# A change to a kernel

A Trainium2 kernel in raw Bass. Each change is traced through the code before it is run; then its result is given, and at the end why.

## The inputs

From the reference program:

~~~python
D_MODEL = 1024
BATCH = 1
SEQ = 2048
DEPTH = 1
DEC_BATCH = 8
DEC_SEQ = 16
PAST_LEN = 1024
CHUNK = 64
Q_BLOCK = 128
HD = 64
FOX_HEADS = 8
FOX_WIDTH = FOX_HEADS * HD
DIFF_HEADS = 4
DIFF_WIDTH = DIFF_HEADS * 2 * HD
N_BUCKETS = 32
MAX_DISTANCE = 128
NORM_EPS = 1e-6
SCALE = HD ** -0.5
NEG_INF = -1e30
_SIZES = (FOX_WIDTH, FOX_WIDTH, FOX_WIDTH, FOX_WIDTH, FOX_HEADS,
          DIFF_WIDTH, DIFF_WIDTH, DIFF_WIDTH, DIFF_WIDTH, D_MODEL, D_MODEL)
IN_WIDTH = sum(_SIZES)
SPLIT_POINTS = tuple(sum(_SIZES[:i + 1]) for i in range(len(_SIZES) - 1))
kernel_name = "fox_diffattn_gated_hybrid_stream_step"
_drawn_inputs = setup_inputs
def setup_inputs(seed: int = 0) -> dict:
    key = jax.random.key(seed)
    ks = jax.random.split(key, 24)
    nrm = lambda k, shape, s=1.0: jax.random.normal(k, shape, jnp.float32) * s
    return {
        "x_prompt": nrm(ks[0], (BATCH, SEQ, D_MODEL)),
        "x_sample": nrm(ks[1], (DEC_BATCH, DEC_SEQ, D_MODEL)),
        "cache_fox_k": nrm(ks[2], (DEPTH, DEC_BATCH, PAST_LEN, FOX_HEADS, HD)),
        "cache_fox_v": nrm(ks[3], (DEPTH, DEC_BATCH, PAST_LEN, FOX_HEADS, HD)),
        "cache_fox_logf": jax.nn.log_sigmoid(3.0 + nrm(ks[4], (DEPTH, DEC_BATCH, PAST_LEN, FOX_HEADS))),
        "cache_diff_k": nrm(ks[5], (DEPTH, DEC_BATCH, PAST_LEN, DIFF_HEADS, 2, HD)),
        "cache_diff_v": nrm(ks[6], (DEPTH, DEC_BATCH, PAST_LEN, DIFF_HEADS, 2 * HD)),
        "norm_in_g": 1.0 + nrm(ks[7], (DEPTH, D_MODEL), 0.05),
        "w_in": nrm(ks[8], (DEPTH, D_MODEL, IN_WIDTH), D_MODEL ** -0.5),
        "b_forget": 3.0 + nrm(ks[9], (DEPTH, FOX_HEADS), 0.5),
        "lambda_q1": nrm(ks[10], (DEPTH, HD), 0.1),
        "lambda_k1": nrm(ks[11], (DEPTH, HD), 0.1),
        "lambda_q2": nrm(ks[12], (DEPTH, HD), 0.1),
        "lambda_k2": nrm(ks[13], (DEPTH, HD), 0.1),
        "subln_g": 1.0 + nrm(ks[14], (DEPTH, 2 * HD), 0.05),
        "w_up_fox": nrm(ks[15], (DEPTH, FOX_WIDTH, D_MODEL), FOX_WIDTH ** -0.5),
        "w_up_diff": nrm(ks[16], (DEPTH, DIFF_WIDTH, D_MODEL), DIFF_WIDTH ** -0.5),
        "w_o": nrm(ks[17], (DEPTH, D_MODEL, D_MODEL), D_MODEL ** -0.5),
        "rel_bias": nrm(ks[18], (N_BUCKETS, DIFF_HEADS), 0.5),
        "final_norm_g": 1.0 + nrm(ks[19], (D_MODEL,), 0.05),
    }
def setup_inputs(seed=0):
    import zlib
    import numpy as np
    out = dict(_drawn_inputs(seed))
    spreads = {}
    factors = {'cache_fox_logf': 4.818, 'lambda_q1': 8.0, 'lambda_q2': 3.144, 'subln_g': 4.587}
    for name, (base, spread) in spreads.items():
        noise = np.random.default_rng([zlib.crc32(name.encode()), seed]).standard_normal(out[name].shape)
        drawn = base * np.exp(spread * noise) if base else spread * noise
        out[name] = __import__('jax').numpy.asarray(drawn.astype(out[name].dtype))
    for name, factor in factors.items():
        out[name] = (out[name] * factor).astype(out[name].dtype)
    return out
~~~

## The kernel

This version passes the check below. Parts that the changes do not touch are left out, as marked.

~~~python
import collections
import itertools
import math
from contextlib import ExitStack
import numpy as np
import concourse.bass as bass
from concourse import mybir
F32 = mybir.dt.float32
F32R = mybir.dt.float32r
BF16 = mybir.dt.bfloat16
ALU = mybir.AluOpType
ACT = mybir.ActivationFunctionType
AX = mybir.AxisListType
D_MODEL, SEQ, DEC_BATCH, DEC_SEQ, PAST = 1024, 2048, 8, 16, 1024
HD, FOX_HEADS, DIFF_HEADS = 64, 8, 4
# ... lines 16 to 20 left out
P = 128
# ... lines 22 to 30 left out
class Scope:
    def __init__(self, nc, ctx, prefix, keep):
        self.nc, self.ctx, self.prefix, self.keep = nc, ctx, prefix, keep
    def sb(self, name, shape, dt=F32):
        return self.ctx.enter_context(self.nc.sbuf_tensor(self.prefix + name, shape, dt))
    def ps(self, name, shape, dt=F32):
        return self.ctx.enter_context(self.nc.psum_tensor(self.prefix + name, shape, dt))
    def sem(self, name):
        sem = self.nc.alloc_semaphore(name=self.prefix + name)
# ... lines 40 to 42 left out
PASS_COLS = [1024, 1152]
# ... lines 44 to 47 left out
COLUMNS = [("f", COL["fl"], 0)] + qkv("qkv", PAIRS[0])
# ... lines 49 to 51 left out
NT = len(COLUMNS)
NG = 2 * NT
def project(nc, d, keep, link):
    s = Scope(nc, None, "p_", keep)
    KT, KEYS, SEQS = KEY_TILES_S, PAST + DEC_SEQ, 4
    with ExitStack() as first:
# ... lines 58 to 63 left out
        add = r_.sb("add", [P, KEYS])
# ... lines 65 to 88 left out
    with ExitStack() as space:
# ... lines 90 to 97 left out
        ev = s.sb("ev", [P, 2, PASS_COLS[1]])
        ev_hi, ev_lo = s.sb("ev_hi", [P, PASS_COLS[1]], F32R), s.sb("ev_lo", [P, PASS_COLS[1]], F32R)
        rows = s.sb("rows", [P, PASS_COLS[1]])
        stat = s.sb("stat", [P, 4, TILES])
        ms, root, rstd = stat[:, 0], stat[:, 1], stat[:, 2]
        eps, bias, one = stat[:, 3, 0:1], stat[0:FOX_HEADS, 3, 1:2], stat[0:P, 3, 2:3]
        lf_rows = s.sb("lf_rows", [P, PASS_PROMPT[1], FOX_HEADS])
        with ExitStack() as first:
# ... lines 106 to 115 left out
            wide = t_.sb("wide", [P, 2, DIFF_HEADS, REL])
            band = t_.sb("band", [P, 2, DIFF_HEADS, BAND])
# ... lines 118 to 135 left out
    f_act, f_dve, lf_out, lf_stored = s.sem("f_act"), s.sem("f_dve"), s.sem("lf_out"), s.sem("lf_stored")
# ... lines 137 to 271 left out
    def unit(n):
# ... lines 273 to 279 left out
        return sum(2 if unit(i)[2] else 3 for i in range(n))
# ... lines 281 to 289 left out
        at = t if p == 0 else t - 8
# ... lines 291 to 293 left out
    def store_rows(sp, g, made, done):
        kind, p, ft = kind_of(g), pass_of(g), COLUMNS[g % NT][2]
        name, n_p = ("diff_" if ft >= 4 else "fox_") + kind, PASS_PROMPT[p] * P
        for i in range(4):
            part, col = slice(32 * i, 32 * i + 32), ft % 4 * P + 32 * i
# ... lines 299 to 303 left out
    def sync(sp):
        for ev_ in EVENTS:
# ... lines 306 to 323 left out
            elif what == "LW":
# ... lines 325 to 327 left out
                col = COLUMNS[g % NT][1]
# ... lines 329 to 386 left out
                        skew = bass.AP(d["wide"].tensor, (y * DIFF_HEADS + h) * P * REL + P - 1 + y, [[REL - 1, P], [1, BAND]])
# ... lines 388 to 432 left out
            elif what == "U":
# ... lines 434 to 452 left out
                for b in range(SEQS):
                    for m in range(2):
# ... lines 455 to 457 left out
                        else:
                            row = (g * SEQS + b) * FOX_HEADS + ft * 2 + m
# ... lines 460 to 503 left out
        at, n = chunks(g)[c]
# ... lines 505 to 543 left out
    def scalar(act):
        nc.scalar.preload_act_table_set("sqrt_and_friends")
        act.wait_ge(eps_set, 2)
        for ev_ in EVENTS:
# ... lines 548 to 554 left out
            elif what == "N":
# ... lines 556 to 559 left out
                nc.scalar.activation(xn[:, t % 2, :], x[:, t % 3, :], ACT.Square, scale=D_MODEL ** -0.5,
                                     accum_out=ms[:, t:t + 1]).then_inc(squared, 1)
                act.wait_ge(squared, t + 1)
                nc.scalar.activation(root[:, t:t + 1], ms[:, t:t + 1], ACT.Sqrt, bias=eps).then_inc(rooted, 1)
            elif what == "H":
                t, half = ev_[1:]
                n = turn_at[ev_]
                p, cols = h_cols(t)
# ... lines 568 to 596 left out
            elif what == "Q":
# ... lines 598 to 602 left out
                nc.scalar.activation(by_half(e_s[:, 0:PAST]), by_bank(tab[:, 0:PAST]), ACT.Exp, bias=s_stat[:, 0:1],
                                     accum_out=s_stat[:, 1:2])
                nc.scalar.activation(e_s[:, PAST:KEYS], tab[:, PAST:KEYS], ACT.Exp, bias=s_stat[:, 0:1],
                                     accum_out=s_stat[:, 3:4]).then_inc(weighed, 1)
# ... lines 607 to 609 left out
    def vector(dve):
# ... lines 611 to 614 left out
        for ev_ in EVENTS:
# ... lines 616 to 632 left out
            elif what == "H":
                t, half = ev_[1:]
                n = turn_at[ev_]
                p, cols = h_cols(t)
                dve.wait_ge(h_hi_out, 2 * t + half + 1)
                ks = slice(4 * half, 4 * half + 4)
# ... lines 639 to 697 left out
            elif what == "UL":
                dve.wait_ge(set_made, 3)
                dve.wait_ge(sel_in, 16 * 5)
                for i in range(2):
                    nc.vector.tensor_tensor_reduce(out=lam_prod[:, i, :], in0=lam_in[:, 2 * i, :], in1=lam_in[:, 2 * i + 1, :],
                                                   scale=1.0, scalar=0.0, op0=ALU.mult, op1=ALU.add,
                                                   accum_out=coef[:, i:i + 1]).then_inc(set_made, 1)
# ... lines 705 to 773 left out
    def tensor(pe):
# ... lines 775 to 780 left out
        for ev_ in EVENTS:
# ... lines 782 to 790 left out
            elif what == "M":
# ... lines 792 to 801 left out
                for k in range(DK):
                    hi, lo = w_hi[g % 2][:, k, :], w_lo[g % 2][:, k, :]
# ... lines 804 to 845 left out
            elif what == "E":
# ... lines 847 to 850 left out
                if h < 2:
                    for t in range(4):
                        kt = h * 4 + t
# ... lines 854 to 897 left out
MERGE_EVEN = 5
MERGE_LAST = TOKENS - MERGE_EVEN * MERGE_N
N_DIFF = 4
STAGED = 8
def merge(nc, d, keep, link):
    s = Scope(nc, None, "e_", keep)
    N = MERGE_N
# ... lines 905 to 913 left out
    with ExitStack() as space:
# ... lines 915 to 924 left out
        s.sb("space", [P, 2 * P])
# ... lines 926 to 928 left out
        cols = s.sb("cols", [P, 16])
# ... lines 930 to 951 left out
    width = lambda c: N if c < MERGE_EVEN else MERGE_LAST
# ... lines 953 to 1064 left out
    def sync(sp, events):
        att = link["attention"]
        for ev_ in events:
# ... lines 1068 to 1071 left out
            elif what == "LW":
# ... lines 1073 to 1076 left out
                name, row = ("w_up_fox", k) if k < 4 else ("w_up_diff", k - 4)
# ... lines 1078 to 1143 left out
    def scalar(act, events):
        for ev_ in events:
# ... lines 1146 to 1186 left out
            elif what == "RA":
# ... lines 1188 to 1192 left out
                nc.scalar.activation(banks_of[tt][h][:], x[:, r % 2, h * 512:h * 512 + 512], ACT.Square, scale=D_MODEL ** -0.5,
                                     accum_out=row_col(r, h)).then_inc(squared, 1)
# ... lines 1195 to 1202 left out
    def vector(dve, events):
        for ev_ in events:
# ... lines 1205 to 1267 left out
            elif what == "RB":
                r = row_at[ev_[1:]]
                dve.wait_ge(squared, 2 * r + 2)
                nc.vector.tensor_scalar(row_col(r, 2), row_col(r, 0), row_col(r, 1), EPS, ALU.add, ALU.add).then_inc(row_step, 1)
            elif what == "RC":
# ... lines 1273 to 1276 left out
                nc.vector.tensor_scalar(nt, row_col(r, 2), inv, inv, ALU.mult, ALU.mult).then_inc(row_step, 1)
                dve.wait_ge(row_step, 4 * r + 2)
                nc.vector.tensor_scalar(nt, nt, -0.5, 1.5, ALU.mult, ALU.add).then_inc(row_step, 1)
                dve.wait_ge(row_step, 4 * r + 3)
                nc.vector.tensor_scalar(inv, inv, nt, None, ALU.mult).then_inc(row_step, 1)
                dve.wait_ge(row_step, 4 * r + 4)
                nc.vector.scalar_tensor_tensor(x[:, r % 2, :], x[:, r % 2, :], inv, gain[:], ALU.mult,
                                               ALU.mult).then_inc(out_made, 1)
    def tensor(pe, events):
        for ev_ in events:
            what = ev_[0]
            if what == "MN":
# ... lines 1289 to 1296 left out
                nc.tensor.matmul(mean[k % 2][:, 0:width(c)], ones[:], sq[:, k % 2, 0:width(c)], start=True, stop=True).then_inc(mean_made, 1)
            elif what == "U":
# ... lines 1299 to 1307 left out
                for side in range(2):
                    for k in range(4):
# ... lines 1310 to 1312 left out
                        col = slice(dt % 4 * P, dt % 4 * P + P)
                        hi, lo = up_hi[dt // 4][:, ft, col], up_lo[dt // 4][:, ft, col]
# ... lines 1315 to 1319 left out
            elif what == "O":
# ... lines 1321 to 1328 left out
                for k in range(DK):
                    if tt == 0 and h == 0:
                        pe.wait_ge(m_lo_made, c * 8 + k + 1)
                    hi, lo = m_hi[:, k, tt * P:(tt + 1) * P], m_lo[:, k, tt * P:(tt + 1) * P]
# ... lines 1333 to 1340 left out
BAND = 2 * P
REL = 3 * P
# ... lines 1343 to 1354 left out
QUERIES = 4 * P
BLOCKS = SEQ // QUERIES
CHUNK_KEYS = 1024
def prompt_attention(nc, d, keep, link):
    s = Scope(nc, None, "a_", keep)
    MAPS = 2
    FT = 8
    pair_of = lambda f: f // 2 + 4 * (f % 2)
    ROW_C = HD + 2
    E_SLOTS, W_SLOTS = 6, 3
    with ExitStack() as space:
        s.ctx = space
        maps = [[[s.sb(f"{n}_0{m}", [P, SEQ], F32R) for m in range(MAPS)] for n in ("q1", "k1", "q2", "k2")]]
    yield
    with ExitStack() as space:
        s.ctx = space
        with ExitStack() as small:
# ... lines 1372 to 1379 stand in the diff
            lam_in, lam = s.sb("lam_in", [P, 4, HD]), s.sb("lam", [P, 8])
            causal = s.sb("causal", [P, 1, P], BF16)
            v = [s.sb("v0", [P, PROMPT_TILES, P])]
            link["v0"] = v[0]
            run = s.sb("run", [P, 2, MAPS, QUERIES])
# ... lines 1385 to 1391 stand in the diff
        w = s.sb("w", [P, W_SLOTS, QUERIES])
        o = s.sb("o", [P, 2, QUERIES])
        v.append(s.sb("v1", [P, PROMPT_TILES, P]))
        band = s.sb("band", [P, 2, BAND])
        s.sb("space_b", [P, BAND])
        sa = [s.ps(f"sa{i}", [P, CHUNK_KEYS]) for i in range(2)]
        cT = s.ps("cT", [P, 512])
        op = s.ps("op", [P, QUERIES])
        sb_ = [s.ps(f"sb{m}", [P, QUERIES]) for m in range(MAPS)]
    yield
    maps_in = [[s.sem(f"maps_in{f}{m}") for m in range(MAPS)] for f in range(2)]
    side_in, v_in = ([s.sem(f"{n}{f}") for f in range(2)] for n in ("side_in", "v_in"))
    const_in, const_set = s.sem("const_in"), s.sem("const_set")
    ones_set, causal_set = [s.sem(f"ones_set{f}") for f in range(2)], s.sem("causal_set")
    a_scored, a_maxed, a_summed = s.sem("a_scored"), s.sem("a_maxed"), s.sem("a_summed")
    f_dve, f_act, c_turned = s.sem("f_dve"), s.sem("f_act"), s.sem("c_turned")
    c_in = [s.sem(f"c_in{i}") for i in range(2)]
    b_scored, e_made, w_made, multiplied = (s.sem(n) for n in ("b_scored", "e_made", "w_made", "multiplied"))
    a_biased, b_biased = s.sem("a_biased"), s.sem("b_biased")
# ... lines 1411 to 1413 left out
    o_made = s.sem("o_made")
    stored = [s.sem(f"stored{i}") for i in range(2)]
    NB = FT * BLOCKS
    A_UNITS = []
    B_UNITS = []
# ... lines 1419 to 1424 stand in the diff
        B_UNITS += [(b, kt) for kt in range(4 * Q + 4)]
    NA, NU = len(A_UNITS), len(B_UNITS)
    NUF = NU // FT
    is_diff = lambda b: b // BLOCKS % 2 == 1
    n_sums = list(itertools.accumulate([0] + [is_diff(a[0]) for a in A_UNITS]))
    n_added = list(itertools.accumulate([0] + [not is_diff(b) and kt > 0 for b, kt in B_UNITS]))
    n_total = list(itertools.accumulate([0] + [not is_diff(b) for b in range(NB)]))
# ... lines 1432 to 1448 stand in the diff
    n_band = list(itertools.accumulate([0] + [in_band(b, kt) for b, kt in B_UNITS]))
    dve_at, act_at = {}, {}
    for b in range(NB):
        for step in ((["min", "gap", "scale", "add"] if is_diff(b) else ["min"]) if two(b) else []) + ["const", "hi", "lo"]:
            dve_at[b, step] = len(dve_at) + 1
        for step in ((["exp"] if two(b) else []) + ["ln"] if is_diff(b) else []):
            act_at[b, step] = len(act_at) + 1
    def side_total(f):
# ... lines 1457 to 1463 stand in the diff
        head = [[] for _ in range(HEAD_FIRST + HEAD_SLOTS)]
        head[0] += [("I", 0)]
        for n in range(6 * MAPS):
            head[1 + n] += [("LM", 0, n // 6, n % 6)]
        head[4] += [("LS", 0)]
        head[6 * MAPS - 1] += [("I", 2)]
        head[6 * MAPS + 1] += [("LV", 0)]
# ... lines 1471 to 1476 left out
        for n in range(HEAD_SLOTS):
            two_ = [2 * n, 2 * n + 1]
            head[HEAD_FIRST + n] += [("A", a) for a in two_]
            head[HEAD_FIRST + n] += [("X", a) for a in two_ if a + 1 < 2 * HEAD_SLOTS]
            if finish:
                close(head[HEAD_FIRST + n], finish.pop(0))
            b = A_UNITS[two_[1]][0]
# ... lines 1484 to 1486 left out
        def pass_a(until):
            nonlocal done
            while done < until:
                b = A_UNITS[done][0]
# ... lines 1491 to 1494 left out
                if done > a_first[b]:
                    out.append(("X", done - 1))
# ... lines 1497 to 1518 left out
        for u in range(NU):
            b, kt = B_UNITS[u]
# ... lines 1521 to 1532 left out
            if u >= 2 and is_diff(B_UNITS[u - 2][0]):
# ... lines 1534 to 1539 left out
            if b // BLOCKS == FT - 1:
                out += [("MERGE", ev) for ev in link["merge"]["early"].get(u - b_first[NB - BLOCKS], [])]
# ... lines 1542 to 1555 left out
                bank_before[ev_] = latest["sum"]
            latest["turn"] = ev_[1]
    def valid(u):
        b, kt = B_UNITS[u]
        return slice(max(0, kt - 4 * (b % BLOCKS)) * P, QUERIES)
    def banks(width):
# ... lines 1562 to 1567 stand in the diff
            return sa[a % 2][:, 0:width]
        return sa[a % 2][:].rearrange("p (b n) -> p b n", b=2)[:, :, 0:width // 2]
    def sync(sp, events):
        def load_side(f):
            z = f % 2
            if f % 2:
                for layout in range(2):
                    sp.dma_start(band[:, layout, :], d["band"][layout, f // 2]).then_inc(side_in[z], 16)
            else:
                if f == 0:
                    sp.wait_ge(ones_set[0], 4)
                for m in range(MAPS):
                    sp.dma_start(k2[z][m][HD:HD + 2, :].bitcast(F32), d["nck"][f + m]).then_inc(side_in[z], 16)
# ... lines 1581 to 1588 stand in the diff
            vsrc, col = d["diff_v_p"] if f % 2 else d["fox_v_p"], f // 2
            if f >= 2:
                sp.wait_ge(multiplied, (f - 1) * NUF)
            sp.dma_start(v[z][:], vsrc.rearrange("(t p) n -> p t n", p=P)
                         [:, :, col * P:(col + 1) * P]).then_inc(v_in[z], 16)
        def load(f):
            load_side(f)
            for m in range(MAPS):
# ... lines 1597 to 1599 left out
        for ev in events:
            if ev == ("I", 0):
                sp.dma_start(ident[:], d["ident"]).then_inc(const_in, 16)
                for n, name in enumerate(("lambda_q1", "lambda_k1", "lambda_q2", "lambda_k2")):
                    sp.dma_start(lam_in[:, n, :], d[name].to_broadcast([P, HD])).then_inc(const_in, 16)
# ... lines 1605 to 1614 left out
            elif ev[0] == "L" and ev[2] == 0:
                f = ev[1]
                sp.wait_ge(b_scored, (f - 1) * 2 * NUF)
                load(f)
            elif ev[0] == "O":
                b = ev[1]
                f, Q = b // BLOCKS, b % BLOCKS
                if is_diff(b):
# ... lines 1623 to 1625 left out
                sp.dma_start(d["oT"][pair_of(f), :, Q * QUERIES:(Q + 1) * QUERIES], o[:, b % 2, :]).then_inc(stored[b % 2], 16)
    def gpsimd(pool, events):
        for ev in events:
            if ev == ("I", 0):
                for m in range(MAPS):
                    nc.gpsimd.memset(k2[0][m][HD:HD + 4, :].bitcast(F32), 1.0).then_inc(ones_set[0], 1)
                    nc.gpsimd.memset(q2[0][m][HD:HD + 4, :].bitcast(F32), 1.0).then_inc(ones_set[0], 1)
                pool.wait_ge(ones_set[0], 4)
                nc.gpsimd.memset(ones[:], 1.0).then_inc(ones_made, 1)
                nc.gpsimd.memset(causal[:], 0.0).then_inc(causal_set, 1)
                pool.wait_ge(causal_set, 1)
# ... lines 1637 to 1648 stand in the diff
                b = ev[1]
                pool.wait_ge(op_taken, n_total[b + 1])
                pool.wait_ge(e_masked, n_edge[b_last[b] + 1])
                pool.wait_ge(total_out, n_total[b + 1])
                pool.wait_ge(o_guessed, n_total[b + 1])
                n, now = 3 * n_total[b], o[:, b % 2, :]
                nc.gpsimd.tensor_tensor(now, now, o_inv[:], ALU.mult).then_inc(o_step, 1)
                pool.wait_ge(o_step, n + 1)
                nc.gpsimd.tensor_scalar(now, now, -1.0, 2.0, ALU.mult, ALU.add).then_inc(o_step, 1)
                pool.wait_ge(o_step, n + 2)
                nc.gpsimd.tensor_tensor(o_inv[:], o_inv[:], now, ALU.mult).then_inc(o_step, 1)
                pool.wait_ge(o_step, n + 3)
                nc.gpsimd.tensor_tensor(now, o_raw[:], o_inv[:], ALU.mult).then_inc(o_divided, 1)
                pool.wait_ge(o_divided, n_total[b + 1])
            elif ev[0] == "E" and on_edge(*B_UNITS[ev[1]]):
# ... lines 1664 to 1667 left out
                else:
                    pool.wait_ge(ones_set[1], 6)
                at = valid(u).start
                square = e[:, u % E_SLOTS, :, at:at + P]
                nc.gpsimd.affine_select(out=square, in_=square, compare_op=ALU.is_ge, fill=0.0, base=0,
                                        pattern=[[0, MAPS], [1, P]], channel_multiplier=-1).then_inc(e_masked, 1)
            elif ev[0] == "F" and ev[2] == 4:
                b = ev[1]
                f, Q = b // BLOCKS, b % BLOCKS
# ... lines 1677 to 1683 stand in the diff
            if ev == ("I", 1):
                nc.scalar.preload_act_table_set("natural_log_exp_and_others")
            elif ev[0] == "MERGE":
                link["merge"]["scalar"](act, [ev[1]])
            elif ev == ("I", 2):
                act.wait_ge(const_in, 16 * 5)
                nc.scalar.copy(ident16[:], ident[:]).then_inc(const_set, 1)
                act.wait_ge(const_set, 3)
                nc.scalar.activation(lam[:, 2:3], lam[:, 0:1], ACT.Exp).then_inc(const_set, 1)
                nc.scalar.activation(lam[:, 3:4], lam[:, 1:2], ACT.Exp).then_inc(const_set, 1)
            elif ev[0] == "SUM":
# ... lines 1695 to 1703 left out
                nc.scalar.activation(o_inv[:], o_inv[:], ACT.Exp, scale=-1.0).then_inc(o_guessed, 1)
            elif ev[0] == "O" and not is_diff(ev[1]):
                b = ev[1]
                act.wait_ge(multiplied, b_last[b] + 1)
                if n_total[b]:
                    act.wait_ge(o_divided, n_total[b])
                nc.scalar.copy(o_raw[:], op[:]).then_inc(op_taken, 1)
            elif ev[0] == "X" and is_diff(A_UNITS[ev[1]][0]):
                b, m, t, c = A_UNITS[ev[1]]
# ... lines 1713 to 1726 stand in the diff
                        src = scaled_sum[:, 0, :]
                    else:
                        act.wait_ge(a_summed, n_sums[a_last[b] + 1])
                        src = total[:, b % 2, 0, :]
                    if b:
                        act.wait_ge(f_dve, dve_at[b - 1, "const"])
                    nc.scalar.activation(log_sum[:, 0, :], src, ACT.Ln).then_inc(f_act, 1)
            elif ev[0] == "E":
                u = ev[1]
                cols = valid(u)
                for m in range(MAPS):
                    if in_band(*B_UNITS[u]):
                        act.wait_ge(b_biased, 2 * n_band[u] + m + 1)
                    else:
                        act.wait_ge(b_scored, 2 * u + m + 1)
                    if m == 0 and u >= E_SLOTS:
                        if is_diff(B_UNITS[u - E_SLOTS][0]):
# ... lines 1744 to 1747 left out
                    nc.scalar.activation(e[:, u % E_SLOTS, m, cols], sb_[m][:, cols], ACT.Exp).then_inc(e_made, 1)
    def vector(dve, events):
        for ev in events:
            if ev == ("I", 2):
                dve.wait_ge(const_in, 16 * 5)
                for n in range(2):
                    nc.vector.tensor_tensor_reduce(out=lam_prod[:, n, :], in0=lam_in[:, 2 * n, :], in1=lam_in[:, 2 * n + 1, :],
                                                   scale=1.0, scalar=0.0, op0=ALU.mult, op1=ALU.add,
                                                   accum_out=lam[:, n:n + 1]).then_inc(const_set, 1)
                dve.wait_ge(const_set, 5)
                nc.vector.tensor_tensor(lam[:, 4:5], lam[:, 3:4], lam[:, 2:3], ALU.subtract).then_inc(const_set, 1)
                dve.wait_ge(const_set, 6)
                nc.vector.tensor_scalar(lam[:, 5:6], lam[:, 4:5], -LAMBDA_INIT, None, ALU.add).then_inc(const_set, 1)
                dve.wait_ge(const_set, 7)
            elif ev[0] == "MERGE":
                link["merge"]["vector"](dve, [ev[1]])
# ... lines 1764 to 1779 stand in the diff
            elif ev[0] == "F":
# ... lines 1781 to 1797 stand in the diff
                    if not two(b):
                        dve.wait_ge(a_maxed, a_last[b] + 1)
                    top = nm[:, 0, :] if two(b) else nmax[:, z, 0, :]
                    nc.vector.tensor_copy(const[:, 0, :], top).then_inc(f_dve, 1)
                elif ev[2] == 2:
                    dve.wait_ge(f_act, act_at[b, "ln"])
                    if b:
                        dve.wait_ge(c_turned, b)
                    top = nm[:, 0, :] if two(b) else nmax[:, z, 0, :]
                    nc.vector.tensor_tensor(const[:, 0, :], top, log_sum[:, 0, :], ALU.subtract).then_inc(f_dve, 1)
                elif ev[2] == 4:
# ... lines 1809 to 1811 left out
                    nc.vector.tensor_copy(c_hi[:], cT[0:8, 0:P]).then_inc(f_dve, 1)
                    dve.wait_ge(f_dve, dve_at[b, "hi"])
                    nc.vector.tensor_tensor(c_lo[:], cT[0:8, 0:P], c_hi[:].bitcast(F32), ALU.subtract).then_inc(f_dve, 1)
            elif ev[0] == "E" and in_band(*B_UNITS[ev[1]]):
                u = ev[1]
                t0 = B_UNITS[u][1] - 4 * (B_UNITS[u][0] % BLOCKS)
                lo, hi = max(t0, 0) * P, min(t0 + 2, 4) * P
                if t0 <= 0:
                    dve.wait_ge(side_in[1], side_total(B_UNITS[u][0] // BLOCKS))
                for m in range(MAPS):
                    dve.wait_ge(b_scored, 2 * u + m + 1)
                    nc.vector.tensor_tensor(sb_[m][:, lo:hi], sb_[m][:, lo:hi], band[:, 1, lo - t0 * P:hi - t0 * P],
                                            ALU.add).then_inc(b_biased, 1)
            elif ev[0] == "W" and is_diff(B_UNITS[ev[1]][0]):
                u = ev[1]
                cols = valid(u)
                dve.wait_ge(e_made, 2 * u + 2)
                dve.wait_ge(multiplied, u - W_SLOTS + 1)
                nc.vector.scalar_tensor_tensor(w[:, u % W_SLOTS, cols], e[:, u % E_SLOTS, 1, cols], lam[:, 5:6],
                                               e[:, u % E_SLOTS, 0, cols], ALU.mult, ALU.add).then_inc(w_made, 1)
            elif ev[0] == "R" and not is_diff(B_UNITS[ev[1]][0]) and B_UNITS[ev[1]][1] > 0:
                u = ev[1]
                b, kt = B_UNITS[u]
                cols, n = valid(u), n_total[b] % 2
                now, sum_ = e[:, u % E_SLOTS, :, cols], run[:, n, :, cols]
                dve.wait_ge(e_made, 2 * u + 2)
                if on_edge(b, kt):
                    dve.wait_ge(e_masked, n_edge[u + 1])
                if kt == 1:
# ... lines 1841 to 1843 left out
                    if cols.start:
                        nc.vector.tensor_copy(run[:, n, :, 0:cols.start], before[:, :, 0:cols.start])
                    nc.vector.tensor_tensor(sum_, before[:, :, cols], now, ALU.add).then_inc(e_added, 1)
                else:
                    dve.wait_ge(e_added, n_added[u])
                    nc.vector.tensor_tensor(sum_, sum_, now, ALU.add).then_inc(e_added, 1)
            elif ev[0] == "O":
                b = ev[1]
                if is_diff(b):
                    dve.wait_ge(multiplied, b_last[b] + 1)
                    if b >= 2:
                        dve.wait_ge(stored[b % 2], b // 2 * 16)
                    nc.vector.tensor_copy(o[:, b % 2, :], op[:]).then_inc(o_made, 1)
    def tensor(pe, events):
        def scores_a(a):
            b, m, t, c = A_UNITS[a]
# ... lines 1860 to 1867 stand in the diff
            if a >= 2 and is_diff(A_UNITS[a - 2][0]):
                pe.wait_ge(a_summed, n_sums[a - 1])
# ... lines 1870 to 1875 stand in the diff
                k0 = c * CHUNK_KEYS + b0
# ... lines 1877 to 1892 stand in the diff
            f, Q = b // BLOCKS, b % BLOCKS
            z = f % 2
            if u == b_first[b]:
                pe.wait_ge(c_in[b % 2], (b // 2 + 1) * 64)
            r = max(0, kt - 4 * Q)
            c0 = min(r, 2) * P
            ks = slice(kt * P, (kt + 1) * P)
            for m in range(MAPS):
                if u:
                    pe.wait_ge(e_made, 2 * u + m - 1)
# ... lines 1903 to 1910 stand in the diff
            if is_diff(b):
                pe.wait_ge(w_made, n_diff[u + 1])
            else:
                pe.wait_ge(e_made, 2 * u + 2)
                if on_edge(b, kt):
                    pe.wait_ge(e_masked, n_edge[u + 1])
            if kt == 0 and b % BLOCKS == 0:
                pe.wait_ge(v_in[z], 16 * (b // BLOCKS // 2 + 1))
            if kt == 0 and b and is_diff(b - 1):
                pe.wait_ge(o_made, b - n_total[b])
            elif kt == 0 and b:
                pe.wait_ge(op_taken, n_total[b])
            final = kt - 4 * Q == 3
            cols = valid(u)
            if is_diff(b):
                last = nc.tensor.matmul(op[:, cols], v[z][:, kt, :], w[:, u % W_SLOTS, cols], start=(kt == 0), stop=final)
            else:
                for m in range(MAPS):
                    last = nc.tensor.matmul(op[m * HD:(m + 1) * HD, cols], v[z][:, kt, m * HD:(m + 1) * HD],
                                            e[:, u % E_SLOTS, m, cols], start=(kt == 0), stop=final)
            last.then_inc(multiplied, 1)
        for ev in events:
            if ev == ("I", 3):
                pe.wait_ge(ones_set[0], 4)
# ... lines 1935 to 1945 left out
            elif ev[0] == "SUM":
# ... lines 1947 to 1949 left out
                pe.wait_ge(f_dve, dve_at[bank_before[ev], "lo"])
# ... lines 1951 to 1954 left out
            elif ev[0] == "F" and ev[2] == 3:
                b = ev[1]
                pe.wait_ge(f_dve, dve_at[b, "const"])
                if ev in bank_before:
                    pe.wait_ge(total_out, n_total[bank_before[ev] + 1])
                nc.tensor.transpose(cT[0:8, 0:P], const[:, 0, :], ident[:]).then_inc(c_turned, 1)
# ... lines 1961 to 1963 left out
    def pair_done(sp):
        sp.wait_ge(b_scored, (FT - 1) * 2 * NUF)
        sp.wait_ge(multiplied, (FT - 1) * NUF)
    def first_stored(sp):
        sp.wait_ge(stored[0], 16 * ((NB - BLOCKS) // 2 + 1))
    def scores_free(pe):
        pe.wait_ge(a_summed, n_sums[NA])
    def done(eng):
# ... lines 1972 to 1974 left out
        eng.wait_ge(f_dve, dve_at[NB - 1, "lo"])
# ... lines 1976 to 1989 left out
SCRATCH = dict(q_hi=(8, P, SEQ), q_lo=(8, P, SEQ), k_hi=(8, P, SEQ), k_lo=(8, P, SEQ),
# ... lines 1991 to 1993 left out
               band=(2, DIFF_HEADS, P, BAND), bandS=(DIFF_HEADS, DEC_SEQ, P + DEC_SEQ))
# ... lines 1995 to 2004 left out
def attend(nc, d, keep):
    link = {}
    with ExitStack() as ctx:
        first, second, third = project(nc, d, keep, link), prompt_attention(nc, d, keep, link), merge(nc, d, keep, link)
# ... lines 2009 to 2013 left out
        last = next(third)
        after = next(second)
        before = next(first)
# ... lines 2017 to 2066 left out
~~~

## The check

Each version is built for the chip and then run in the instruction-level simulator with its race detector on. The run must end, and the outputs must be finite and agree with the reference within bounds. A version can fail by a data race, a semaphore race, a deadlock, NaN or inf, wrong values, a read of memory that it has not written, or a refusal by the build. The simulator fills memory that was never written with NaN and refuses most reads of bytes that still belong to an earlier tile.

## Change 1, to the kernel above

~~~diff
--- before.py
+++ after.py
@@ -1372,8 +1372,9 @@
             s.ctx = small
             with ExitStack() as early:
                 lam_prod = Scope(nc, early, "a_", keep).sb("lam_prod", [P, 2, HD])
-            nmax, total = s.sb("nmax", [P, 2, 2, 8]), s.sb("total", [P, 2, 2, 8])
-            nm, gap, log_sum, const = (s.sb(n, [P, 2, 8]) for n in ("nm", "gap", "log_sum", "const"))
+            nmax, total = s.sb("nmax", [P, 2, 4, 8]), s.sb("total", [P, 2, 4, 8])
+            nm, log_sum, const = (s.sb(n, [P, 2, 8]) for n in ("nm", "log_sum", "const"))
+            gap = s.sb("gap", [P, 4, 8])
             scaled_sum = s.sb("scaled_sum", [P, 2, 8])
             c_hi, c_lo = s.sb("c_hi", [8, P], F32R), s.sb("c_lo", [8, P], F32R)
             ident, ident16 = s.sb("ident", [P, P]), s.sb("ident16", [P, P], BF16)
@@ -1385,7 +1386,7 @@
             ones = s.sb("ones", [P, HD])
             o_raw, o_inv = s.sb("o_raw", [P, QUERIES]), s.sb("o_inv", [P, QUERIES])
         s.ctx = space
-        s.sb("space", [P, 6 * D_MODEL])
+        s.sb("space", [P, 6 * D_MODEL + P])
         maps.append([[s.sb(f"{n}_1{m}", [P, SEQ], F32R) for m in range(MAPS)] for n in ("q1", "k1", "q2", "k2")])
         q1, k1, q2, k2 = ([maps[f][n] for f in range(2)] for n in range(4))
         e = s.sb("e", [P, E_SLOTS, MAPS, QUERIES])
@@ -1419,6 +1420,9 @@
     for b in range(NB):
         Q = b % BLOCKS
         for t in range(4):
+            if b // BLOCKS % 2:
+                A_UNITS += [(b, None, t, c) for c in range(Q + 1)]
+                continue
             for m in range(MAPS):
                 for c in range(1 + Q // 2):
                     A_UNITS.append((b, m, t, c))
@@ -1432,17 +1436,20 @@
     on_edge = lambda b, kt: not is_diff(b) and kt >= 4 * (b % BLOCKS)
     n_edge = list(itertools.accumulate([0] + [on_edge(b, kt) for b, kt in B_UNITS]))
     n_diff = list(itertools.accumulate([0] + [is_diff(b) for b, kt in B_UNITS]))
-    a_width = lambda a: min(CHUNK_KEYS, (4 * (a[0] % BLOCKS) + a[2] + 1) * P - CHUNK_KEYS * a[3])
+    chunk = lambda b: CHUNK_KEYS // 2 if is_diff(b) else CHUNK_KEYS
+    a_width = lambda a: min(chunk(a[0]), (4 * (a[0] % BLOCKS) + a[2] + 1) * P - chunk(a[0]) * a[3])
+    a_cols = lambda a: a_width(a) * (2 if is_diff(a[0]) else 1)
+    n_chunks = lambda b: b % BLOCKS + 1 if is_diff(b) else 1 + b % BLOCKS // 2
     a_first = {b: min(i for i, a in enumerate(A_UNITS) if a[0] == b) for b in range(NB)}
     a_last = {b: max(i for i, a in enumerate(A_UNITS) if a[0] == b) for b in range(NB)}
     b_first = {b: min(i for i, u in enumerate(B_UNITS) if u[0] == b) for b in range(NB)}
     b_last = {b: max(i for i, u in enumerate(B_UNITS) if u[0] == b) for b in range(NB)}
-    two = lambda b: b % BLOCKS >= 2
+    two = lambda b: n_chunks(b) > 1
     def banded(a):
         b, m, t, c = a
         tile = 4 * (b % BLOCKS) + t
-        first = max((tile - 1) * P, c * CHUNK_KEYS)
-        end = c * CHUNK_KEYS + a_width(a)
+        first = max((tile - 1) * P, c * chunk(b))
+        end = c * chunk(b) + a_width(a)
         return (end - first, first - (tile - 1) * P) if is_diff(b) and first < end else None
     n_biased = list(itertools.accumulate([0] + [banded(a) is not None for a in A_UNITS]))
     in_band = lambda b, kt: is_diff(b) and kt >= 4 * (b % BLOCKS) - 1
@@ -1457,7 +1464,7 @@
         return 32 * (f // 2 + 1)
     LEAD = 9
     STEP = 300
-    a_work = list(itertools.accumulate([0] + [a_width(unit) + STEP for unit in A_UNITS]))
+    a_work = list(itertools.accumulate([0] + [a_cols(unit) + STEP for unit in A_UNITS]))
     RATE = 1.04 * a_work[NA] / NU
     FINISH = ["X", 0, 1, 2, None, None, 3]
     def events():
@@ -1562,6 +1569,10 @@
         if width <= 512:
             return [(0, width)]
         return [(0, width // 2), (width // 2, width // 2)]
+    def maps_of(a):
+        return sa[a % 2][:].rearrange("p (m n) -> p m n", m=MAPS)
+    def by_map(x):
+        return x.rearrange("p (m t) -> p m t", m=MAPS)
     def scores_of(a):
         width = a_width(A_UNITS[a])
         if width <= 512:
@@ -1581,8 +1592,9 @@
         def load_map(f, m, n):
             z, hi, lo = f % 2, slice(0, HD), slice(HD, P)
             rows = slice(m * HD, (m + 1) * HD)
+            high = lo if z and m else hi
             tensor, part, x = ((q1, hi, "q_hi"), (k1, hi, "k_lo"), (q1, lo, "q_lo"), (k1, lo, "k_hi"),
-                               (q2, hi, "q_hi"), (k2, hi, "k_hi"))[n]
+                               (q2, high, "q_hi"), (k2, high, "k_hi"))[n]
             sp.dma_start(tensor[z][m][part, :].bitcast(F32), d[x][pair_of(f), rows, :]).then_inc(maps_in[z][m], 16)
         def load_v(f):
             z = f % 2
@@ -1637,12 +1649,13 @@
                 nc.gpsimd.affine_select(out=causal[:, 0], in_=causal[:, 0], compare_op=ALU.is_ge, fill=NEG, base=0,
                                         pattern=[[-1, P]], channel_multiplier=1).then_inc(causal_set, 1)
             elif ev == ("I", 1):
-                for m in range(MAPS):
-                    nc.gpsimd.memset(k2[1][m][HD:HD + 4, :].bitcast(F32), 1.0).then_inc(ones_set[1], 1)
-                    nc.gpsimd.memset(q2[1][m][HD:HD + 4, :].bitcast(F32), 1.0).then_inc(ones_set[1], 1)
+                nc.gpsimd.memset(k2[1][0][HD:HD + 4, :].bitcast(F32), 1.0).then_inc(ones_set[1], 1)
+                nc.gpsimd.memset(q2[1][0][HD:HD + 4, :].bitcast(F32), 1.0).then_inc(ones_set[1], 1)
+                nc.gpsimd.memset(k2[1][1][0:HD, :].bitcast(F32), 0.0).then_inc(ones_set[1], 1)
+                nc.gpsimd.memset(q2[1][1][0:HD, :].bitcast(F32), 0.0).then_inc(ones_set[1], 1)
                 pool.wait_ge(ones_set[1], 4)
-                for m in range(MAPS):
-                    nc.gpsimd.memset(k2[1][m][HD:HD + 2, :].bitcast(F32), 0.0).then_inc(ones_set[1], 1)
+                nc.gpsimd.memset(k2[1][0][HD:HD + 2, :].bitcast(F32), 0.0).then_inc(ones_set[1], 1)
+                nc.gpsimd.memset(k2[1][1][0:2, :].bitcast(F32), 1.0).then_inc(ones_set[1], 1)
             elif ev[0] == "MERGE":
                 link["merge"]["gpsimd"](pool, [ev[1]])
             elif ev[0] == "O" and not is_diff(ev[1]):
@@ -1677,7 +1690,8 @@
                 pool.wait_ge(f_dve, dve_at[b, "lo"])
                 for m in range(MAPS):
                     for r, part in enumerate((c_hi, c_lo)):
-                        pool.dma_start(q2[f % 2][m][ROW_C + r:ROW_C + r + 1, Q * QUERIES:(Q + 1) * QUERIES].bitcast(F32),
+                        row = r if f % 2 and m else ROW_C + r
+                        pool.dma_start(q2[f % 2][m][row:row + 1, Q * QUERIES:(Q + 1) * QUERIES].bitcast(F32),
                                      part[4 * m:4 * m + 4, :].bitcast(F32)).then_inc(c_in[b % 2], 16)
     def scalar(act, events):
         for ev in events:
@@ -1713,14 +1727,17 @@
                 act.wait_ge(a_maxed, ev[1] + 1)
                 if b >= 2 and ev[1] == a_first[b]:
                     act.wait_ge(f_dve, dve_at[b - 2, "const"])
-                col = 4 * m + t
-                nc.scalar.activation(scores_of(ev[1]), scores_of(ev[1]), ACT.Exp, bias=nmax[:, b % 2, c, col:col + 1],
-                                     accum_out=total[:, b % 2, c, col:col + 1]).then_inc(a_summed, 1)
+                for m in range(MAPS):
+                    col, own = 4 * m + t, maps_of(ev[1])[:, m, 0:a_width(A_UNITS[ev[1]])]
+                    last = nc.scalar.activation(own, own, ACT.Exp, bias=nmax[:, b % 2, c, col:col + 1],
+                                                accum_out=total[:, b % 2, c, col:col + 1])
+                last.then_inc(a_summed, 1)
             elif ev[0] == "F" and is_diff(ev[1]):
                 b = ev[1]
                 if ev[2] == 0 and two(b):
                     act.wait_ge(f_dve, dve_at[b, "gap"])
-                    nc.scalar.activation(gap[:], gap[:], ACT.Exp).then_inc(f_act, 1)
+                    now = gap[:, 0:n_chunks(b), :]
+                    nc.scalar.activation(now, now, ACT.Exp).then_inc(f_act, 1)
                 elif ev[2] == 1:
                     if two(b):
                         act.wait_ge(f_dve, dve_at[b, "add"])
@@ -1764,16 +1781,20 @@
             elif ev[0] == "A":
                 b, m, t, c = A_UNITS[ev[1]]
                 dve.wait_ge(a_scored, ev[1] + 1)
-                col = 4 * m + t
+                width = a_width(A_UNITS[ev[1]])
                 if banded(A_UNITS[ev[1]]):
                     n, at = banded(A_UNITS[ev[1]])
-                    if (m, c) == (0, 0):
+                    if c == 0:
                         dve.wait_ge(side_in[1], side_total(b // BLOCKS))
-                    b0, n_b = banks(a_width(A_UNITS[ev[1]]))[-1]
-                    end = n_b + (512 if b0 else 0)
-                    square = sa[ev[1] % 2][:, end - n:end]
-                    nc.vector.tensor_tensor(square, square, band[:, 0, at:at + n], ALU.add).then_inc(a_biased, 1)
+                    square = maps_of(ev[1])[:, :, width - n:width]
+                    bias = band[:, 0:1, at:at + n].to_broadcast([P, MAPS, n])
+                    nc.vector.tensor_tensor(square, square, bias, ALU.add).then_inc(a_biased, 1)
                     dve.wait_ge(a_biased, n_biased[ev[1] + 1])
+                if is_diff(b):
+                    nc.vector.tensor_reduce(by_map(nmax[:, b % 2, c, :])[:, :, t], maps_of(ev[1])[:, :, 0:width],
+                                            AX.X, ALU.max, negate=True).then_inc(a_maxed, 1)
+                    continue
+                col = 4 * m + t
                 axes = AX.X if a_width(A_UNITS[ev[1]]) <= 512 else AX.XY
                 nc.vector.tensor_reduce(nmax[:, b % 2, c, col:col + 1], scores_of(ev[1]),
                                         axes, ALU.max, negate=True).then_inc(a_maxed, 1)
@@ -1781,17 +1802,19 @@
                 b, z = ev[1], ev[1] % 2
                 if ev[2] == 0 and two(b):
                     dve.wait_ge(a_maxed, a_last[b] + 1)
-                    nc.vector.tensor_tensor(nm[:, 0, :], nmax[:, z, 0, :], nmax[:, z, 1, :], ALU.min).then_inc(f_dve, 1)
+                    n_c = n_chunks(b)
+                    nc.vector.tensor_reduce(nm[:, 0, :], nmax[:, z, 0:n_c, :].rearrange("p c k -> p k c"), AX.X, ALU.min).then_inc(f_dve, 1)
                     dve.wait_ge(f_dve, dve_at[b, "min"])
                     if is_diff(b):
-                        nc.vector.tensor_tensor(gap[:, 0, :], nm[:, 0, :], nmax[:, z, 0, :], ALU.subtract)
-                        nc.vector.tensor_tensor(gap[:, 1, :], nm[:, 0, :], nmax[:, z, 1, :], ALU.subtract).then_inc(f_dve, 1)
+                        nc.vector.tensor_tensor(gap[:, 0:n_c, :], nm[:, 0:1, :].to_broadcast([P, n_c, 8]), nmax[:, z, 0:n_c, :],
+                                                ALU.subtract).then_inc(f_dve, 1)
                 elif ev[2] == 1 and two(b) and is_diff(b):
                     dve.wait_ge(f_act, act_at[b, "exp"])
                     dve.wait_ge(a_summed, n_sums[a_last[b] + 1])
-                    nc.vector.tensor_tensor(gap[:], gap[:], total[:, z], ALU.mult).then_inc(f_dve, 1)
+                    now = gap[:, 0:n_chunks(b), :]
+                    nc.vector.tensor_tensor(now, now, total[:, z, 0:n_chunks(b), :], ALU.mult).then_inc(f_dve, 1)
                     dve.wait_ge(f_dve, dve_at[b, "scale"])
-                    nc.vector.tensor_tensor(scaled_sum[:, 0, :], gap[:, 0, :], gap[:, 1, :], ALU.add).then_inc(f_dve, 1)
+                    nc.vector.tensor_reduce(scaled_sum[:, 0, :], now.rearrange("p c k -> p k c"), AX.X, ALU.add).then_inc(f_dve, 1)
                 elif ev[2] == 2 and not is_diff(b):
                     if b:
                         dve.wait_ge(c_turned, b)
@@ -1860,8 +1883,9 @@
             f, tile = b // BLOCKS, 4 * (b % BLOCKS) + t
             z = f % 2
             if (b % BLOCKS, t, c) == (0, 0, 0):
-                pe.wait_ge(maps_in[z][m], 96 * (f // 2 + 1))
-                if m == 0:
+                for m_ in range(MAPS) if is_diff(b) else [m]:
+                    pe.wait_ge(maps_in[z][m_], 96 * (f // 2 + 1))
+                if not m:
                     pe.wait_ge(side_in[z], side_total(f))
                 if f == 1:
                     pe.wait_ge(ones_set[1], 6)
@@ -1870,6 +1894,16 @@
             elif a >= 2:
                 pe.wait_ge(a_maxed, a - 1)
             qs = slice(tile * P, (tile + 1) * P)
+            if is_diff(b):
+                wide = max(a_width(A_UNITS[a]), 2 * P)
+                ks = slice(c * chunk(b), c * chunk(b) + wide)
+                for m in range(MAPS):
+                    nc.tensor.matmul(maps_of(a)[:, m, 0:wide], q1[z][m][:, qs], k1[z][m][:, ks], start=True, stop=False)
+                for m in range(MAPS):
+                    rows = slice(m * HD, m * HD + HD)
+                    last = nc.tensor.matmul(maps_of(a)[:, m, 0:wide], q2[z][m][rows, qs], k2[z][m][rows, ks], start=False, stop=True)
+                last.then_inc(a_scored, 1)
+                return
             for half, (b0, n_b) in enumerate(banks(a_width(A_UNITS[a]))):
                 wide = max(n_b, 2 * P)
                 out = sa[a % 2][:, half * 512:half * 512 + wide]
@@ -1877,16 +1911,12 @@
                 adds = []
                 for kt in range(tile + 1):
                     at = kt * P - k0
-                    if not is_diff(b) and kt == tile and 0 <= at < n_b:
+                    if kt == tile and 0 <= at < n_b:
                         adds.append((slice(at, at + P), causal[:, 0]))
                 high = (q2[z][m][0:ROW_C, qs], k2[z][m][0:ROW_C, k0:k0 + wide])
-                if is_diff(b):
-                    nc.tensor.matmul(out, q1[z][m][:, qs], k1[z][m][:, k0:k0 + wide], start=True, stop=False)
-                    last = nc.tensor.matmul(out, *high, start=False, stop=True)
-                else:
-                    last = nc.tensor.matmul(out, *high, start=True, stop=not adds)
-                    for cols, msk in adds:
-                        last = nc.tensor.matmul(out[:, cols], ident16[:], msk, start=False, stop=True)
+                last = nc.tensor.matmul(out, *high, start=True, stop=not adds)
+                for cols, msk in adds:
+                    last = nc.tensor.matmul(out[:, cols], ident16[:], msk, start=False, stop=True)
             last.then_inc(a_scored, 1)
         def scores_b(u):
             b, kt = B_UNITS[u]
@@ -1903,8 +1933,8 @@
                 out = sb_[m][:, c0:QUERIES]
                 qs = slice(Q * QUERIES + c0, (Q + 1) * QUERIES)
                 nc.tensor.matmul(out, k1[z][m][:, ks], q1[z][m][:, qs], start=True, stop=False)
-                nc.tensor.matmul(out, k2[z][m][0:ROW_C + 2, ks], q2[z][m][0:ROW_C + 2, qs], start=False,
-                                 stop=True).then_inc(b_scored, 1)
+                rows = slice(0, P if z and m else ROW_C + 2)
+                nc.tensor.matmul(out, k2[z][m][rows, ks], q2[z][m][rows, qs], start=False, stop=True).then_inc(b_scored, 1)
         def product(u):
             b, kt = B_UNITS[u]
             z, Q = b // BLOCKS % 2, b % BLOCKS
~~~

### Trace

1. The hunks in order.
 - `nmax`, `total` become [P,2,4,8], `gap` becomes [P,4,8], and the `space` reservation grows by P floats.
 - Diff blocks get `A_UNITS` of `(b, None, t, c)`, with c in range(Q+1).
 - `chunk`, `a_width`, `a_cols`, `n_chunks`, `two` and `banded` are redefined, and `a_work` uses `a_cols`.
 - `maps_of` gives one half of `sa` to each map, and `by_map` splits the 8 columns of `nmax` by map.
 - `load_map` puts the high parts of diff map 1 in rows 64-127.
 - The `("I", 1)` memsets change rows, and the c-row DMA uses rows 0 and 1 for diff map 1.
 - ACT "X" issues two activations with one `a_summed` increment, and the exp of `gap` takes `n_chunks` rows.
 - DVE "A" adds the band to both maps and reduces both. "F" uses reductions over chunks.
 - PE `scores_a` gets a diff branch, and `scores_b` uses all 128 rows for diff map 1.

2. Space. Bytes per partition in `small`: nmax and total 512, nm/log_sum/const 192, gap 128, scaled_sum 64, c_hi/c_lo 1024, ident 512, ident16 256, lam_in 1024, lam 32, causal 256, v0 8192, run 8192, ones 256, o_raw/o_inv 4096. The sum is 24736. The old reservation of 24576 would be too little. The new one is 24576 + 512 = 25088, so `maps[1]` starts past the small tensors. The printed tensors of the attention, with `maps[0]`, add to about 202240 bytes against roughly 212992 usable. How project and merge interleave is in lines left out, so the effect of the 512-byte shift on them cannot be traced.

3. `lam_prod` (512 bytes) was released before `nmax`, and now lies under nmax plus total. Can its write land late? DVE writes it in `("I", 2)` and increments `const_set`, and then runs `dve.wait_ge(const_set, 5)`. The increments are ident16 1, products 2, exps 2, so 5 needs all of them. The DVE writes to nmax follow that, and the ACT writes to total follow `a_maxed`. The overlap is ordered.

4. Units. For Q=0 a diff block has 4 units of widths 128, 256, 384, 512. For Q=3 each t has c=0..3, widths 512,512,512,(t+1)*128. One diff feature tile has 4*(1+2+3+4)=40 units, and a fox one keeps 48. Map m occupies 512 fp32 of `sa[a % 2]`, exactly one bank.

5. `wide = max(width, 256)` writes unread columns when t=0 and c=Q. At Q=3 the keys reach 1536+256=1792, inside SEQ=2048, and the output stays within 512 columns. All keys are loaded, since PE waits `maps_in[z][m_]` at 96 for both maps on the first diff unit. `if not m` also takes None, so the side wait remains.

6. The PE groups. Each bank gets a full q1/k1 matmul with start=True, then a K=64 product with start=False. Map 0 uses rows 0-63 and bank 0; map 1 uses rows 64-127 and bank 1. Could the two row tiles collide? The Trainium skill forbids different row tiles in one bank at the same time, and here the banks differ. `first_mm` clears only its own bank. Matmuls finish in order on this engine, so the single `a_scored` on the last covers all four.

7. The contents of q2/k2 for diff map 1. DMA fills rows 64-127. Memset zeroes rows 0-63 of both; after `ones_set[1]` reaches 4, k2 rows 0 and 1 become 1.0. The c DMA writes q2 rows 0 and 1. In `scores_b` over 128 rows: c_hi + c_lo, zeros for rows 2-63, then high by high. That is the intended sum, with no unwritten row. For map 0, k2 rows 64,65 are zero and 66,67 one, with c at 66,67. Six increments occur, matching `pe.wait_ge(ones_set[1], 6)`.

8. Order on these rows: A reads rows 64-127 of map 1 or 0-63 of map 0, never the c rows being written. `scores_b` waits `c_in` at 64 per visit: 2 maps × 2 parts × 16. The c DMA follows the memset on the Pool queue behind the completion wait at 4. The memset for diff map 1 now touches rows 0-63 of tensors that before the change were memset in rows 64-67. Which earlier tile held those bytes is not printed.

9. DVE bias. Q=0,t=0: first=0, n=128, at=128. Q=1,t=0: c=0 gives first=384, n=128, at=0, and c=1 gives n=128, at=128. t=1, c=1: n=256, at=0; t=1, c=0 has first=end and gives None. Each band is at the tail, matching `width - n:width`. The first unit of a feature tile is Q=0, t=0, c=0, so it is banded and takes the `side_in` wait. `n_biased` counts one per unit, and one increment is made. The broadcast is a zero step over a free dim, while the partition dim is untouched, and only one input is in PSUM.

10. The reduction reads [P,2,width] across two banks and writes [P,2] to columns t and 4+t. ACT waits `a_maxed` at ev+1 before reading the biases. Its two activations fill total columns t and 4+t. Does the increment on the second cover the first? ScalarE's queue is strict FIFO per the Trainium skill, and the two work on separate banks and columns with nothing between them. The passing "Q" branch has an activation without an increment ahead of one with it, so the detector accepts that arrangement. `n_sums` still counts one per diff unit, so the PE wait `n_sums[a - 1]` includes unit a-2.

11. The finish. `two` is now Q>=1 for diff and Q>=2 for fox. `dve_at` and `act_at` are built from it, so the step numbers agree. For Q=1, n_c=2: nm is the min of two negated maxima, gap is nm minus each, exp is applied, the result is multiplied by total and summed over c. Signs: -M + M_c <= 0, correct. For Q=3 all four rows were written. The "gap" step formerly had two instructions and one increment; now one and one. Q=0 uses row 0 directly. Reuse of `total` two blocks later waits `dve_at[b-2, "const"]`, which itself follows `ln`, hence all sums. The same chain protects nmax against ACT's late bias read.

12. Event order. `pass_a` and the closing steps use `a_first`, `a_last` and `a_work`, all derived from the new list. Parity alternates, since every slot is by a%2. A fox unit after diff units waits `a_summed` for a-2; a diff unit after fox waits `a_maxed`. No cycle appears in the printed lines; the bodies of the scheduler are left out.

13. No step finds a failing access, missing increment or illegal operand. The riskiest new accesses are the q2 rows 0-1 of diff map 1, closed by the zero memsets, `pool.wait_ge(ones_set[1], 4)` and the `c_in` wait. The 512-byte displacement against unseen allocations keeps some doubt. The forecast is a pass.

Verdict before the run: it passes the check (chance of passing: 77 in 100).

### Result

The version passed the check. It also gave the right result on a Trainium2 chip.

## Why change 1 passed

A near version failed with a data race:

~~~text
RaceCondition: Single-core race (core 0)
WRITE(a_o_inv) without proper synchronization with prior op WRITE(a_q1_10) that updates a_maps_in10 to 16, but this WRITE only waited on a_maps_in10 >= 0. The prior op is SDMA packets on HWDGE queue of SP (qSPDynamicHW) engines 0,1,2,3,4,5,6,7,8,9,10,11,12,13,14,15 (#922 on engine 0).
Prior Instruction I-1400 :  SP DMACopy out=[dt.float32@a_q1_10_set:[[2048, 64], [1, 2048]]] in=[dt.float32@scratch_q_hi_set+1048576:[[2048, 64], [1, 2048]]] queue=qSPDynamicHW mode=Copy oob_is_err=True cce_op=AluOpType.bypass single_packet=False ant_dge_precooked=False  update:S[a_maps_in10]+=16
[cut]
~~~

From that version to this one:

~~~diff
--- before.py
+++ after.py
@@ -1387,5 +1387,5 @@
             o_raw, o_inv = s.sb("o_raw", [P, QUERIES]), s.sb("o_inv", [P, QUERIES])
         s.ctx = space
-        s.sb("space", [P, 6 * D_MODEL])
+        s.sb("space", [P, 6 * D_MODEL + P])
         maps.append([[s.sb(f"{n}_1{m}", [P, SEQ], F32R) for m in range(MAPS)] for n in ("q1", "k1", "q2", "k2")])
         q1, k1, q2, k2 = ([maps[f][n] for f in range(2)] for n in range(4))
~~~

The place most likely to break is the storage shared by `small` and the `space` reservation. Once `small` closes, `s.sb("space", ...)` is allocated over the same bytes and `maps[1]` follows it, so the reservation must cover every tensor in `small`. With the larger `nmax`, `total` and `gap`, those tensors take 24736 bytes per partition. The kernel before the change took 24416, 160 below its 24576. Change 1 adds 320, and `6 * D_MODEL + P` reserves 25088, which leaves 352 spare.

The near version differs only in keeping `6 * D_MODEL`. `o_inv`, the last tensor in `small`, then runs from 22688 to 24736, while the first tensor of `maps[1]`, `q1_10`, starts at 24576. They share 160 bytes. The message names these two: `WRITE(a_o_inv)` against the load `WRITE(a_q1_10)`, with the write waiting only for `a_maps_in10 >= 0`. The part of the message shown, which is cut, does not name the instruction that writes `o_inv`. No wait was written for the pair because the code treats them as separate tensors.

The deciding rule comes from the code's layout, and the message confirms it. The byte positions assume allocation in the printed order without padding.

The trace in hindsight. Step 2 decided the case: it adds `small` to 24736, says "The old reservation of 24576 would be too little", and finds 25088 enough. Recounted, these hold, as does its 202240. Step 13 calls the q2 rows the riskiest access, although the near version failed at the place step 2 measured. The simulator pass settles the doubt about the 512-byte shift for this build, and the chip run gave the right result. Steps 2, 8 and 12 left allocation in `project` and `merge`, the earlier owner of rows 0-63 and the scheduler bodies open, since those lines are left out. Step 10's cover of two activations by one increment rests partly on the "Q" branch as an analogy.

To carry over. When a change enlarges tensors in a scope whose bytes are held by a hand-sized placeholder after the scope closes, add up the scope in bytes and compare it with the placeholder; an excess puts the scope's last tensor under the next allocation, with no wait between them.
